# A change to a kernel

A Trainium2 kernel in raw Bass. Each change is traced through the code before it is run; then its result is given, and at the end why.

## The inputs

From the reference program:

~~~python
D_MODEL = 1024
BATCH = 1
SEQ = 512
DEPTH = 2
N_MIXERS = 2
QK_DIM = 64
V_DIM = 2 * QK_DIM
N_HEADS = D_MODEL // V_DIM
ROPE_DIM = QK_DIM // 4
ROPE_THETA = 500000.0
Q_BLOCK = 128
POOL_WINDOWS = (2, 4, 8, 16)
N_POOL_GROUPS = len(POOL_WINDOWS)
POOL_GROUP = D_MODEL // N_POOL_GROUPS
D_FF = 4 * D_MODEL
EPS = 1e-6
LAMBDA_STD = 0.1
kernel_name = "hybrid_diffattn_multiscale_pool_encoder"
_drawn_inputs = setup_inputs
def setup_inputs(seed: int = 0) -> dict:
    key = jax.random.key(seed)
    ks = jax.random.split(key, 20)
    n_attn = (DEPTH + N_MIXERS - 1) // N_MIXERS
    n_pool = DEPTH // N_MIXERS
    f32 = jnp.float32
    nrm = lambda k, shape, s: jax.random.normal(k, shape, f32) * s
    x = jax.random.normal(ks[0], (BATCH, SEQ, D_MODEL), f32)
    offsets = jax.random.randint(ks[1], (BATCH, 1), 0, 4096, dtype=jnp.int32)
    positions = (offsets + jnp.arange(SEQ, dtype=jnp.int32)[None, :]).astype(jnp.int32)
    return {
        "x": x,
        "positions": positions,
        "norm_mix": 1.0 + nrm(ks[2], (DEPTH, D_MODEL), 0.05),
        "norm_mlp": 1.0 + nrm(ks[3], (DEPTH, D_MODEL), 0.05),
        "attn_w_qkv": nrm(ks[4], (n_attn, D_MODEL, 3 * D_MODEL), D_MODEL ** -0.5),
        "attn_w_o": nrm(ks[5], (n_attn, N_HEADS * V_DIM, D_MODEL), (N_HEADS * V_DIM) ** -0.5),
        "attn_q_gain": 1.0 + nrm(ks[6], (n_attn, QK_DIM), 0.05),
        "attn_k_gain": 1.0 + nrm(ks[7], (n_attn, QK_DIM), 0.05),
        "attn_lam_q1": nrm(ks[8], (n_attn, QK_DIM), LAMBDA_STD),
        "attn_lam_k1": nrm(ks[9], (n_attn, QK_DIM), LAMBDA_STD),
        "attn_lam_q2": nrm(ks[10], (n_attn, QK_DIM), LAMBDA_STD),
        "attn_lam_k2": nrm(ks[11], (n_attn, QK_DIM), LAMBDA_STD),
        "attn_sub_gain": 1.0 + nrm(ks[12], (n_attn, V_DIM), 0.05),
        "pool_w": nrm(ks[13], (n_pool, N_POOL_GROUPS, POOL_GROUP, POOL_GROUP), POOL_GROUP ** -0.5),
        "pool_scale": 0.5 + nrm(ks[14], (n_pool, D_MODEL), 0.05),
        "mlp_w1": nrm(ks[15], (DEPTH, D_MODEL, D_FF), D_MODEL ** -0.5),
        "mlp_w2": nrm(ks[16], (DEPTH, D_FF, D_MODEL), D_FF ** -0.5),
    }
def setup_inputs(seed=0):
    import zlib
    import numpy as np
    out = dict(_drawn_inputs(seed))
    spreads = {}
    factors = {'attn_lam_k1': 8.0, 'attn_lam_q2': 8.0}
    for name, (base, spread) in spreads.items():
        noise = np.random.default_rng([zlib.crc32(name.encode()), seed]).standard_normal(out[name].shape)
        drawn = base * np.exp(spread * noise) if base else spread * noise
        out[name] = __import__('jax').numpy.asarray(drawn.astype(out[name].dtype))
    for name, factor in factors.items():
        out[name] = (out[name] * factor).astype(out[name].dtype)
    return out
~~~

## The kernel

This version passes the check below. Parts that the changes do not touch are left out, as marked.

~~~python
import math
from contextlib import ExitStack
import numpy as np
import concourse.bass as bass
from concourse import mybir
F32 = mybir.dt.float32
F32R = mybir.dt.float32r
I32 = mybir.dt.int32
ALU = mybir.AluOpType
ACT = mybir.ActivationFunctionType
AX = mybir.AxisListType
P = 128
D = 1024
S = 512
DFF = 4096
QK = 64
VD = 128
NH = D // VD
ROPE = QK // 4
# ... lines 20 to 23 left out
GW = D // NG
EPS = 1e-6
NC = D // P
NT = S // P
BANK = 512
SLAB = 8 * BANK
PIECE = SLAB // 4
FB = 512
NB = DFF // FB
CH = FB // P
LAMBDA_INIT = 0.8 - 0.6 * math.exp(-0.3 * 0)
PAD = max(WINDOWS) // 2
BW = P + 2 * PAD
# ... lines 37 to 53 stand in the diff
MLP1 = POOLS + 1
NSLAB = MLP1 + 2 * NB
MLP_SLAB = (MLP0, MLP1)
Y_MLP = (16, 16 + 8 * NB)
def build_trunk(nc, x, positions, norm_mix, norm_mlp, w_qkv, w_o, q_gain, k_gain, lam_q1, lam_k1,
                lam_q2, lam_k2, sub_gain, pool_w, pool_scale, w1, w2, out):
    ctx = ExitStack()
    with ctx:
        cursor = [-(-nc.sbuf_base // 32) * 32]
        def at(name, shape, dt, offset):
# ... lines 64 to 69 left out
        def sb(name, shape, dt=F32):
            t = at(name, shape, dt, cursor[0])
            cursor[0] += size(shape)
            return t
# ... lines 74 to 77 left out
        def inside(base, *wanted):
            made = []
            for name, shape, dt in wanted:
                made.append(at(name, shape, dt, base))
                base += size(shape)
            return made
        def sem(name):
            return ctx.enter_context(nc.semaphore(name))
        raw = [sb(f"raw{k}", [P, PIECE]) for k in range(4)]
        w_hi = [sb(f"w_hi{k}", [P, SLAB], F32R) for k in range(2)]
        w_lo = [sb(f"w_lo{k}", [P, SLAB], F32R) for k in range(2)]
        x_region = region(16)
        (xT,) = inside(x_region, ("xT", [P, NC, S], F32))
        h_region = region(32)
# ... lines 92 to 101 stand in the diff
            qk_region, ("uT_hi", [P, CH, S], F32R), ("uT_lo", [P, CH, S], F32R),
            ("z", [P, 2, S], F32), ("zz", [P, 2, S], F32), ("r_bc", [P, S], F32),
            ("nsum", [P, S], F32), ("nsq", [P, 2, S], F32))
        zn_hi, zn_lo = inside(qk_region, ("zn_hi", [P, 2, NT, GW], F32R), ("zn_lo", [P, 2, NT, GW], F32R))
# ... lines 106 to 115 stand in the diff
            ("lam_in", [P, 4, QK], F32), ("lam_t", [P, 2, QK], F32), ("ropet", [P, 16, NT * HALF], F32))
        band_f, band, inv_cnt = inside(
            scratch, ("band_f", [P, NG, NT, BW], F32), ("band", [P, NG, NT, BW], F32R),
            ("inv_cnt", [P, NG, S], F32))
        qs0, qs1, qsq0, qsq1, rt0, rt1 = inside(
# ... lines 121 to 126 stand in the diff
        rope_s = [sb(f"rope_s{n}", [P, NT, ROPE]) for n in "qk"]
        minus_half = sb("minus_half", [P, 8])
        gcol = sb("gcol", [P, 4, NC])
        qk_col = sb("qk_col", [P, 2])
        sub_col = sb("sub_col", [P, 1])
# ... lines 132 to 138 left out
        qk_r = sb("qk_r", [P, 2, 8])
        nmax = sb("nmax", [P, 2, 2])
        lsum = sb("lsum", [P, 2, 2])
# ... lines 142 to 147 stand in the diff
        o_rl = sb("o_rl", [P, NT])
        posi = sb("posi", [P, NT], I32)
        posf = sb("posf", [P, NT])
        rope_g = sb("rope_g", [P, 2, ROPE])
        assert cursor[0] <= nc.sbuf_usable_end, (cursor[0], nc.sbuf_usable_end)
        bank = [ctx.enter_context(nc.psum_tensor(f"bank{k}", [P, BANK], F32)) for k in range(8)]
# ... lines 154 to 160 left out
        w_lo_done = sem("w_lo_done")
        consts = sem("consts")
        cols_filled = sem("cols_filled")
        cols_ready = sem("cols_ready")
        sq_done = sem("sq_done")
        v_done = sem("v_done")
        r_done = sem("r_done")
        hn_done = sem("hn_done")
# ... lines 169 to 175 stand in the diff
        proj_done = sem("proj_done")
        qk_copied = sem("qk_copied")
        qk_squared = sem("qk_squared")
        qk_v_done = sem("qk_v_done")
        qk_r_done = sem("qk_r_done")
        qk_ready = sem("qk_ready")
        v_hi_done = sem("v_hi_done")
        v_lo_done = sem("v_lo_done")
# ... lines 184 to 210 stand in the diff
        n_lo = sem("n_lo")
        n_squared = sem("n_squared")
# ... lines 213 to 234 left out
        def wait_used(eng, s):
# ... lines 236 to 239 left out
            elif s < MLP0:
                eng.wait_ge(y_ready, NC * (s - WO0 + 1))
            elif s == POOLS:
                eng.wait_ge(zn_ready, NG)
            else:
                layer = int(s > POOLS)
                j, down = divmod(s - MLP_SLAB[layer], 2)
                if down:
                    eng.wait_ge(y_ready, Y_MLP[layer] + NC * (j + 1))
                else:
# ... lines 250 to 255 stand in the diff
                return w_qkv.rearrange("(c p) n -> p c n", p=P)[:, 2 * k:2 * k + 2, n0:n0 + BANK]
            if slab < MLP0:
# ... lines 258 to 266 left out
        def _(sp):
# ... lines 268 to 304 left out
        def _(pool):
            g = nc.gpsimd
            links = [0]
            def link(ins):
                links[0] += 1
                ins.then_inc(pool_chain, 1)
                pool.wait_ge(pool_chain, links[0])
            g.memset(minus_half[:], -0.5).then_inc(consts, 1)
            g.memset(ones[:], 1.0).then_inc(consts, 1)
# ... lines 314 to 316 left out
            pool.wait_ge(consts, 1)
            for t in range(NT):
# ... lines 319 to 354 stand in the diff
                    if c == 0:
                        if m:
                            pool.wait_ge(n_stat, m)
                        continue
                    first = nsq[:, 0, :] if c == 1 else nsum[:]
                    if c >= 2:
                        pool.wait_ge(n_summed, (NC - 1) * m + c - 1)
                    g.tensor_tensor(nsum[:], first, nsq[:, c % 2, :], ALU.add).then_inc(n_summed, 1)
# ... lines 363 to 387 left out
        def _(act):
# ... lines 389 to 428 left out
            with nc.allow_non_contiguous_dma("gains as columns, a few KB"):
# ... lines 430 to 434 left out
                act.dma_start(sub_col[:], sub_gain.rearrange("(p a) -> p a", a=1)).then_inc(gains_loaded, 16)
                for n, col in enumerate((norm_mlp[0], norm_mix[1], norm_mlp[1], pool_scale)):
                    act.dma_start(gcol[:, n, :], col.rearrange("(c p) -> p c", p=P)).then_inc(gains_loaded, 16)
            def qk_copy(n, src, tile):
                act.wait_ge(proj_done, tile + 1)
# ... lines 440 to 448 stand in the diff
                    tile = NT * s + t
# ... lines 450 to 528 stand in the diff
                        .then_inc(n_hi, 1)
                for c in range(NC):
                    if m or c >= 2:
                        act.wait_ge(n_summed, (NC - 1) * m + (max(1, c - 2) if c >= 2 else 0))
                    a.activation(nsq[:, c % 2, :], xT[:, c, :], ACT.Square).then_inc(n_squared, 1)
            def spread_copy(m):
                act.wait_ge(n_spread, m + 1)
                a.activation(r_bc[:], bank[6][:], ACT.Copy).then_inc(n_rbc, 1)
# ... lines 537 to 549 left out
            def down_phase(s, slot, b, width=PIECE):
                for k in range(4):
                    split_hi(s + 1, k, 1 - slot, width, free=lambda: act.wait_ge(h1_ready, b * CH + CH))
# ... lines 553 to 583 left out
        def _(dve):
            v = nc.vector
            links = [0]
            def link(ins):
                links[0] += 1
                ins.then_inc(dve_chain, 1)
                dve.wait_ge(dve_chain, links[0])
# ... lines 591 to 606 left out
            def split_lo(s, k, slot, width=PIECE):
                if isinstance(s, int):
                    dve.wait_ge(w_hi_done, 4 * s + k + 1)
                else:
                    dve.wait_ge(w_hi_done, s * 4 + (k + 1))
                cols = slice(k * width, (k + 1) * width)
                v.tensor_tensor(w_lo[slot][:, cols], raw[k][:, 0:width], f32(w_hi[slot][:, cols]), ALU.subtract)\
                    .then_inc(w_lo_done, 1)
# ... lines 615 to 625 left out
            T = [ropet[:, n, :] for n in range(16)]
# ... lines 627 to 689 left out
            def qk_sum(n):
                dve.wait_ge(qk_squared, n + 1)
                if n >= 2:
                    dve.wait_ge(qk_r_done, n - 1)
                link(v.tensor_reduce(qk_ss[:, n % 2, :], qsq[n % 2][:].rearrange("p (g d) -> p g d", d=QK), AX.X, ALU.add))
                v.tensor_scalar(qk_v[:, n % 2, :], qk_ss[:, n % 2, :], 1.0 / QK, EPS, ALU.mult, ALU.add)\
                    .then_inc(qk_v_done, 1)
            def qk_norm(n):
                half, which, t = n // 8, n // 4 % 2, n % 4
                dve.wait_ge(qk_r_done, n + 1)
                full, turn = [P, 4, 2, QK], [P, 4, 2, ROPE]
                r = qk_r[:, n % 2, :].rearrange("p (h m) -> p h m", m=2).unsqueeze(3).to_broadcast(full)
                cos_t = rope_c[which][:, t, :].unsqueeze(1).unsqueeze(1).to_broadcast(turn)
                sin_t = rope_s[which][:, t, :].unsqueeze(1).unsqueeze(1).to_broadcast(turn)
                dst = qkn[:, 4 * half:4 * half + 4, which, t, :].rearrange("p h (m d) -> p h m d", m=2)
                link(v.tensor_tensor(dst, qs[n % 2][:].rearrange("p (h m d) -> p h m d", h=4, m=2), r, ALU.mult))
                rc, rs = (rt[k][:].rearrange("p (h m) d -> p h m d", m=2) for k in range(2))
                link(v.tensor_tensor(rc, dst[:, :, :, 0:ROPE], cos_t, ALU.mult))
                link(v.tensor_tensor(rs, dst[:, :, :, 0:ROPE], sin_t, ALU.mult))
# ... lines 709 to 717 stand in the diff
                    if PROJ[s][0] < 2:
                        qk_sum(n)
                        split_lo(s + 1, t, (s + 1) % 2)
# ... lines 721 to 734 stand in the diff
                    dve.wait_ge(exp_done, 2 * (i - 1))
                for m in range(2):
                    last = v.tensor_reduce(nmax[:, i % 2, m:m + 1], bank[2 * (i % 2) + m][:], AX.X, ALU.max,
                                           negate=True)
                last.then_inc(max_done, 1)
            def combine(i):
                q = i % 2
                dve.wait_ge(exp_done, 2 * i + 2)
                link(v.reciprocal(rl[:, q, :], lsum[:, q, :]))
                v.tensor_copy(rl0[:, i:i + 1], rl[:, q, 0:1])
                link(v.scalar_tensor_tensor(mixc[:, q, :], lsum[:, q, 0:1], neg_lam[:, 0:1], rl[:, q, 1:2],
# ... lines 746 to 799 stand in the diff
                        split_lo(s + 1, k, 1 - slot, width)
# ... lines 801 to 807 stand in the diff
                    v.scalar_tensor_tensor(hT_lo[:, c, :], xT[:, c, :], gcol[:, m, c:c + 1], f32(hT_hi[:, c, :]),
                                           ALU.mult, ALU.subtract).then_inc(n_lo, 1)
            def norm_v(m):
                dve.wait_ge(n_stat, m + 1)
                v.tensor_scalar(st_v[:, 0:NT], bank[7][:, 0:NT], 1.0 / D, EPS, ALU.mult, ALU.add).then_inc(n_v, 1)
            def norm_diag(m, n):
                dve.wait_ge(n_r, m + 1)
                v.tensor_tensor(z[:, 0, :].rearrange("p (t q) -> p t q", t=NT), ident[:].unsqueeze(1).to_broadcast([P, NT, P]),
                                st_r[:, 0:NT].unsqueeze(2).to_broadcast([P, NT, P]), ALU.mult).then_inc(n_diag, 1)
# ... lines 817 to 869 left out
        def _(pe):
            def mm(o, lhsT, rhs, start=False, stop=False, **kw):
                return nc.tensor.matmul(o, lhsT, rhs, start=start, stop=stop, **kw)
            def three(o, lh, ll, rh, rl_, start, stop):
                mm(o, lh, rh, start=start)
                mm(o, lh, rl_)
                return mm(o, ll, rh, stop=stop)
            pe.wait_ge(consts, 3)
            def turn_hn(t):
                pe.wait_ge(hn_done, t + 1)
                for half in range(2):
# ... lines 881 to 883 left out
                    for c in range(4):
                        last = nc.tensor.transpose(bank[4 + n % 4][:, c * P:(c + 1) * P],
# ... lines 886 to 889 left out
            def project(tile, dst, halves=(0, 1)):
                s, t = divmod(tile, NT)
                hi, lo = w_hi[s % 2], w_lo[s % 2]
                for c in range(NC // 2 * halves[0], NC // 2 * (halves[-1] + 1)):
                    if t == 0 and c % 2 == 0:
                        pe.wait_ge(w_lo_done, 4 * s + c // 2 + 1)
                    if s == 0 and c % 4 == 0:
                        pe.wait_ge(h_lo_done, 2 * t + c // 4 + 1)
                    cols = slice(t * P, (t + 1) * P)
                    last = three(dst[:], hT_hi[:, c, cols], hT_lo[:, c, cols],
                                 hi[:, c * BANK:(c + 1) * BANK], lo[:, c * BANK:(c + 1) * BANK],
# ... lines 901 to 935 stand in the diff
                    g = f - 2
                    if 0 <= g < F_V:
                        pe.wait_ge(qk_copied, 2 * NT + g + 1)
                    elif F_V <= g < F_WO:
                        pe.wait_ge(v_lo_done, NT + g - F_V + 1)
                    elif F_WO <= g < F_X:
                        pe.wait_ge(y_added, g - F_WO + 1)
                    elif g >= F_X:
                        pe.wait_ge(x_added, g - F_X + 1)
                if f < F_WO:
                    project(NT * AHEAD + f, dst, (half,))
                elif f < F_X:
                    c = f - F_WO
# ... lines 949 to 955 stand in the diff
                    if half:
                        last.then_inc(y_ready, 1)
                else:
                    c = f - F_X
                    for t in (2 * half, 2 * half + 1):
                        if c == 0:
                            pe.wait_ge(x_again_loaded[t], 16)
# ... lines 963 to 1009 stand in the diff
                        for c in (2 * pair, 2 * pair + 1):
                            if ks[0] == 0:
                                if not isinstance(y0, int) or y0 + c >= 4:
                                    pe.wait_ge(y_added, y0 + (c - 3))
                            for k in ks:
                                if pair == 0 and c == 0:
                                    pe.wait_ge(w_lo_done, first_w + (k + 1))
                                    rhs_wait(k)
                                cols = slice(k * D + c * P, k * D + (c + 1) * P)
                                last = three(bank[4 + c % 4][:], w_hi[slot][:, cols], w_lo[slot][:, cols],
                                             rhs_hi(k), rhs_lo(k), k == 0, k == 3)
                            if ks[0] == 3:
                                last.then_inc(y_ready, 1)
            def up(slot, b, first_w, between=None, first=False):
                for f in range(CH):
                    if not first:
                        pe.wait_ge(z_done, b * CH + (f - 3))
                    for c in range(NC):
                        if f == 0 and c % 2 == 0:
                            pe.wait_ge(w_lo_done, first_w + (c // 2 + 1))
                        if f == 0 and between is not None:
                            between(c)
                        cols = slice(c * FB + f * P, c * FB + (f + 1) * P)
                        last = three(bank[f][:], w_hi[slot][:, cols], w_lo[slot][:, cols], hT_hi[:, c, :], hT_lo[:, c, :],
# ... lines 1034 to 1044 stand in the diff
                    last = mm(bank[7][:, t:t + 1], nsum[:, t * P:(t + 1) * P], ones[:, 0:1], start=True, stop=True)
                last.then_inc(n_stat, 1)
            def spread(n):
                pe.wait_ge(n_diag, n + 1)
                mm(bank[6][:], ones[:], z[:, 0, :], start=True, stop=True).then_inc(n_spread, 1)
# ... lines 1050 to 1119 left out
def kernel(**inputs):
# ... lines 1121 to 1128 left out
        args.append(ap[0] if name in _ONE_LAYER else ap)
    args.append(nc.dram_tensor("out", (1, S, D), F32, kind="ExternalOutput").ap())
# ... lines 1131 to 1133 left out
~~~

## The check

Each version is built for the chip and then run in the instruction-level simulator with its race detector on. The run must end, and the outputs must be finite and agree with the reference within bounds. A version can fail by a data race, a semaphore race, a deadlock, NaN or inf, wrong values, a read of memory that it has not written, or a refusal by the build. The simulator fills memory that was never written with NaN and refuses most reads of bytes that still belong to an earlier tile.

## Change 1, to the kernel above

~~~diff
--- before.py
+++ after.py
@@ -37,17 +37,35 @@
 STEPS = NH * NT
 PROJ = ((0, 0), (1, 0), (2, 0), (0, 1), (1, 1), (2, 1))
 AHEAD = 3
-F_V, F_WO, F_X, F_END = 8, 12, 20, 28
+F_V, F_WO, F_X = 8, 12, 20
 def filler_steps():
-    at = {(u // 2, u % 2): u * 13 // 16 for u in range(2 * F_V)}
-    at |= {(8, 0): 13, (8, 1): 14, (9, 0): 15, (9, 1): 16, (10, 0): 19, (10, 1): 19, (11, 0): 20, (11, 1): 21}
-    at |= {(F_WO + k, u): (22, 23, 25, 26, 27, 29, 30, 31)[k] for k in range(NC) for u in range(2)}
-    at |= {(F_X + k, u): STEPS + 1 + k // 2 for k in range(NC) for u in range(2)}
+    at = {(u // 2, u % 2): u * 11 // 16 for u in range(2 * F_V)}
+    at |= {(F_V + u // 2, u % 2): 11 + u * 7 // 8 for u in range(2 * (F_WO - F_V))}
+    at |= {(F_WO, 0): 18, (F_WO + 1, 0): 19, (F_WO, 1): 22, (F_WO + 1, 1): 22}
+    at |= {(F_WO + 2 + u // 2, u % 2): 23 + u * 11 // 12 for u in range(2 * (NC - 2))}
+    at |= {(F_X + k, u): STEPS + 2 + k // 3 for k in range(NC) for u in range(2)}
     return at
 FILL = filler_steps()
-TAKE = {f: FILL[f, 1] + 1 for f in range(F_V)} | {8: 18, 9: 19, 10: 20, 11: 22}
-SPLIT = {4: (0, 1, 3, 4), 5: (6, 8, 10, 12), 6: (14, 16, 18, 20), 7: (23, 25, 27, 29)}
-LAST = STEPS + 7
+TAKE = {f: FILL[f, 1] + 1 for f in range(F_X)}
+SPLIT = {4: (0, 1, 2, 3), 5: (6, 7, 8, 9), 6: (11, 12, 13, 14), 7: (19, 21, 23, 25)}
+LAST = STEPS + 6
+def turns():
+    seq = [(-1, "q", 0), (-1, "k", 0)]
+    for i in range(2, LAST):
+        h, phase = divmod(i, NT)
+        if i - 2 < STEPS:
+            seq.append((i, "map", i - 2))
+        if phase == 1 and h + 1 < NH:
+            seq.append((i, "q", h + 1))
+        if phase == 2 and h + 1 < NH:
+            seq.append((i, "k", h + 1))
+        if phase == 0 and 0 <= h - 2 < NH:
+            seq.append((i, "o", h - 2))
+    seq.insert(2, (1, "q", 1))
+    return seq
+TURNS = turns()
+TURN_NO = {(what, n): k for k, (_, what, n) in enumerate(TURNS)}
+EXTRA = {step: (what, n) for step, what, n in TURNS if what != "map" and step >= 0}
 WO0 = 6
 MLP0 = WO0 + 2
 POOLS = MLP0 + 2 * NB
@@ -92,10 +110,9 @@
         qk_region = region(32)
         v_region = region(16)
         scratch = region(34)
-        qkT_hi = [sb(f"{n}T_hi", [P, S], F32R) for n in "qk"]
-        qkT_lo = [sb(f"{n}T_lo", [P, S], F32R) for n in "qk"]
+        qkT0 = [sb(f"qkT{part}0", [P, 2, S], F32R) for part in ("_hi", "_lo")]
         hT_hi, hT_lo = inside(h_region, ("hT_hi", [P, NC, S], F32R), ("hT_lo", [P, NC, S], F32R))
-        (x_again,) = inside(h_region, ("x_again", [P, NT, D], F32))
+        x_again, y_part = inside(h_region, ("x_again", [P, NT, D], F32), ("y_part", [P, NC, S], F32))
         (qkn,) = inside(qk_region, ("qkn", [P, NH, 2, NT, P], F32))
         oT = inside(qk_region, *[(f"oT{h}", [P, 2, S], F32R) for h in range(NH)])
         uT_hi, uT_lo, z, zz, r_bc, nsum, nsq = inside(
@@ -106,10 +123,12 @@
         (onat,) = inside(qk_region, ("onat", [P, 4, NT, P], F32))
         v_hi, v_lo = inside(v_region, ("v_hi", [P, NT, BANK], F32R), ("v_lo", [P, NT, BANK], F32R))
         (x_nat,) = inside(v_region, ("x_nat", [P, NT, D], F32))
-        aT_hi, aT_lo, p0, p1, a_raw, oc, osq, odiag = inside(
-            scratch, ("aT_hi", [P, NT, S], F32R), ("aT_lo", [P, NT, S], F32R),
-            ("p0", [P, 2, S], F32), ("p1", [P, 2, S], F32), ("a_raw", [P, 2, S], F32),
-            ("oc", [P, S], F32), ("osq", [P, S], F32), ("odiag", [P, NT, P], F32))
+        aT_hi, aT_lo, p0, p1, turn_raw, oc, osq, qkT1_hi, qkT1_lo = inside(
+            scratch, ("aT_hi", [P, 2, S], F32R), ("aT_lo", [P, 2, S], F32R),
+            ("p0", [P, 2, S], F32), ("p1", [P, 2, S], F32), ("turn_raw", [P, 2, S], F32),
+            ("oc", [P, 2, S], F32), ("osq", [P, S], F32),
+            ("qkT1_hi", [P, 2, S], F32R), ("qkT1_lo", [P, 2, S], F32R))
+        qkT_hi, qkT_lo = [qkT0[0], qkT1_hi], [qkT0[1], qkT1_lo]
         probs = [p0, p1]
         hn, g_bc, lam_in, lam_t, ropet = inside(
             scratch, ("hn", [P, 2, D], F32), ("g_bc", [P, D], F32),
@@ -121,6 +140,8 @@
             x_region, ("qs0", [P, S], F32), ("qs1", [P, S], F32), ("qsq0", [P, S], F32), ("qsq1", [P, S], F32),
             ("rt0", [P, 2 * NT, ROPE], F32), ("rt1", [P, 2 * NT, ROPE], F32))
         qs, qsq, rt = [qs0, qs1], [qsq0, qsq1], [rt0, rt1]
+        v2_hi, v2_lo = inside(x_region, ("v2_hi", [P, NT, BANK], F32R), ("v2_lo", [P, NT, BANK], F32R))
+        val_hi, val_lo = [v_hi, v2_hi], [v_lo, v2_lo]
         ident = sb("ident", [P, P])
         ones = sb("ones", [P, P])
         rope_c = [sb(f"rope_c{n}", [P, NT, ROPE]) for n in "qk"]
@@ -142,6 +163,7 @@
         rl = sb("rl", [P, 2, 2])
         mixc = sb("mixc", [P, 2, 1])
         rl0 = sb("rl0", [P, NH * NT])
+        o_ss = sb("o_ss", [P, NT])
         o_sq = sb("o_sq", [P, NT])
         o_v = sb("o_v", [P, NT])
         o_r = sb("o_r", [P, NT])
@@ -169,7 +191,6 @@
         x_turned = sem("x_turned")
         x_added = sem("x_added")
         x_again_loaded = [sem(f"x_again_loaded{k}") for k in range(NT)]
-        aT_copied = sem("aT_copied")
         hn_turned = sem("hn_turned")
         h_hi_done = sem("h_hi_done")
         h_lo_done = sem("h_lo_done")
@@ -184,27 +205,20 @@
         rope_dve = sem("rope_dve")
         rope_act = sem("rope_act")
         lam_exp = sem("lam_exp")
-        qk_turned = sem("qk_turned")
-        qkT_hi_done = sem("qkT_hi_done")
-        qkT_lo_done = sem("qkT_lo_done")
         scored = sem("scored")
         max_done = sem("max_done")
         exp_done = sem("exp_done")
         a_done = sem("a_done")
-        a_turned = sem("a_turned")
-        aT_hi_done = sem("aT_hi_done")
-        aT_lo_done = sem("aT_lo_done")
+        turned = sem("turned")
+        turn_hi_done = sem("turn_hi_done")
+        turn_kept = sem("turn_kept")
+        turn_lo_done = sem("turn_lo_done")
         pv_done = sem("pv_done")
         o_copied = sem("o_copied")
         o_squared = sem("o_squared")
-        o_summed = sem("o_summed")
         o_v_done = sem("o_v_done")
         o_r_done = sem("o_r_done")
-        o_diag_done = sem("o_diag_done")
-        o_spread = sem("o_spread")
         o_normed = sem("o_normed")
-        oT_hi_done = sem("oT_hi_done")
-        oT_lo_done = sem("oT_lo_done")
         y_ready = sem("y_ready")
         y_added = sem("y_added")
         n_hi = sem("n_hi")
@@ -250,6 +264,12 @@
                     eng.wait_ge(h1_ready, CH * (NB * layer + j + 1))
         def f32(ap):
             return ap.bitcast(F32)
+        def turn_dst(what, n):
+            if what == "map":
+                return aT_hi[:, n % 2, :], aT_lo[:, n % 2, :]
+            if what == "o":
+                return oT[n][:, 0, :], oT[n][:, 1, :]
+            return qkT_hi[n % 2][:, "qk".index(what), :], qkT_lo[n % 2][:, "qk".index(what), :]
         def piece(slab, k):
             if slab < WO0:
                 n0 = PROJ[slab][0] * D + PROJ[slab][1] * BANK
@@ -319,36 +339,52 @@
                 pool.wait_ge(v_done, t + 1)
                 g.tensor_tensor(st_r[:, t:t + 1], st_v[:, t:t + 1], minus_half[:, 0:1], ALU.pow)\
                     .then_inc(r_done, 1)
-            def qk_root(n):
+            def qk_square(n):
                 pool.wait_ge(qk_copied, n + 1)
                 if n >= 2:
                     pool.wait_ge(qk_v_done, n - 1)
                 g.tensor_tensor(qsq[n % 2][:], qs[n % 2][:], qs[n % 2][:], ALU.mult).then_inc(qk_squared, 1)
+            def qk_root(n):
                 pool.wait_ge(qk_v_done, n + 1)
                 if n >= 2:
                     pool.wait_ge(qk_ready, n - 1)
                 g.tensor_tensor(qk_r[:, n % 2, :], qk_v[:, n % 2, :], minus_half[:], ALU.pow)\
                     .then_inc(qk_r_done, 1)
+            def turn_lo(what, n):
+                k = TURN_NO[what, n]
+                hi, lo = turn_dst(what, n)
+                pool.wait_ge(turn_kept, k + 1)
+                g.tensor_tensor(lo, turn_raw[:, k % 2, :], f32(hi), ALU.subtract).then_inc(turn_lo_done, 1)
             for n in range(2 * NT):
+                qk_square(n)
                 qk_root(n)
-            for i in range(LAST):
-                if 2 <= i < STEPS + 2:
-                    t = (i - 2) % NT
-                    pool.wait_ge(aT_copied, i - 1)
-                    g.tensor_tensor(aT_lo[:, :, t * P:(t + 1) * P], a_raw[:, i % 2, :].rearrange("p (k t) -> p k t", k=NT),
-                                    f32(aT_hi[:, :, t * P:(t + 1) * P]), ALU.subtract).then_inc(aT_lo_done, 1)
-                for f in range(F_V):
-                    if TAKE[f] == i:
-                        qk_root(2 * NT + f)
+            turn_lo("q", 0)
+            turn_lo("k", 0)
+            for i in range(LAST + 1):
+                if i - 1 in EXTRA:
+                    turn_lo(*EXTRA[i - 1])
                 if i >= 7 and (i - 7) % NT == 0:
                     h = (i - 7) // NT
+                    pool.wait_ge(o_copied, h + 1)
+                    if h:
+                        pool.wait_ge(o_v_done, h)
+                    g.tensor_tensor(osq[:], oc[:, h % 2, :], oc[:, h % 2, :], ALU.mult).then_inc(o_squared, 1)
+                if i >= 8 and (i - 8) % NT == 0:
+                    h = (i - 8) // NT
                     pool.wait_ge(o_v_done, h + 1)
                     link(g.tensor_tensor(o_r[:], o_v[:], minus_half[:, 0:NT], ALU.pow))
                     link(g.tensor_tensor(o_rl[:], o_r[:], rl0[:, NT * h:NT * h + NT], ALU.mult))
-                    if h:
-                        pool.wait_ge(o_spread, h)
-                    g.tensor_tensor(odiag[:], ident[:].unsqueeze(1).to_broadcast([P, NT, P]),
-                                    o_rl[:].unsqueeze(2).to_broadcast([P, NT, P]), ALU.mult).then_inc(o_diag_done, 1)
+                    o_tile = oc[:, h % 2, :].rearrange("p (t d) -> p t d", t=NT)
+                    g.tensor_tensor(o_tile, o_tile, o_rl[:].unsqueeze(2).to_broadcast([P, NT, VD]), ALU.mult)\
+                        .then_inc(o_normed, 1)
+                if 2 <= i < STEPS + 2:
+                    turn_lo("map", i - 2)
+                for f in range(F_V):
+                    if TAKE[f] + 1 == i:
+                        qk_root(2 * NT + f)
+                for f in range(F_V):
+                    if TAKE[f] == i:
+                        qk_square(2 * NT + f)
             def norm(m):
                 for c in range(NC):
                     pool.wait_ge(n_squared, NC * m + c + 1)
@@ -440,9 +476,29 @@
                 if n >= 2:
                     act.wait_ge(qk_ready, n - 1)
                 a.activation(qs[n % 2][:], src[:], ACT.Copy).then_inc(qk_copied, 1)
-            def v_hi_part(t, src, tile):
+            def v_hi_part(half, t, src, tile):
                 act.wait_ge(proj_done, tile + 1)
-                a.activation(v_hi[:, t, :], src[:], ACT.Copy).then_inc(v_hi_done, 1)
+                if half:
+                    act.wait_ge(qk_ready, 4 * NT)
+                a.activation(val_hi[half][:, t, :], src[:], ACT.Copy).then_inc(v_hi_done, 1)
+            def keep_turn(what, n):
+                k = TURN_NO[what, n]
+                hi, _ = turn_dst(what, n)
+                act.wait_ge(turned, k + 1)
+                scale = 1.0
+                if what == "map":
+                    if n >= 2:
+                        act.wait_ge(pv_done, n - 1)
+                elif what == "o":
+                    scale = sub_col[:, 0:1]
+                else:
+                    if n >= 2:
+                        act.wait_ge(scored, NT * (n - 1))
+                    scale = qk_col[:, 0:1] if what == "q" else qk_col[:, 1:2]
+                a.activation(hi, bank[4][:], ACT.Copy, scale=scale).then_inc(turn_hi_done, 1)
+                if k >= 2:
+                    act.wait_ge(turn_lo_done, k - 1)
+                a.activation(turn_raw[:, k % 2, :], bank[4][:], ACT.Copy, scale=scale).then_inc(turn_kept, 1)
             for s in range(AHEAD):
                 for t in range(NT):
                     split_hi(s + 1, t, (s + 1) % 2)
@@ -450,79 +506,50 @@
                     if PROJ[s][0] < 2:
                         qk_copy(tile, bank[tile % 4], tile)
                     else:
-                        v_hi_part(t, bank[tile % 4], tile)
-            def qkT(h):
-                for n in range(2):
-                    act.wait_ge(qk_turned, 2 * h + n + 1)
-                    act.wait_ge(scored, NT * h) if h else None
-                    a.activation(qkT_hi[n][:], bank[n][:], ACT.Copy, scale=qk_col[:, n:n + 1])\
-                        .then_inc(qkT_hi_done, 1)
-            def map_part(i):
-                h, t = divmod(i, NT)
-                act.wait_ge(a_turned, i + 1)
-                if t == 0 and h:
-                    act.wait_ge(pv_done, h)
-                src = bank[4][:].rearrange("p (k t) -> p k t", k=NT)
-                a.activation(aT_hi[:, :, t * P:(t + 1) * P], src, ACT.Copy).then_inc(aT_hi_done, 1)
-                if i >= 2:
-                    act.wait_ge(aT_lo_done, i - 1)
-                a.activation(a_raw[:, i % 2, :], bank[4][:], ACT.Copy).then_inc(aT_copied, 1)
+                        v_hi_part(0, t, bank[tile % 4], tile)
+                        if t == 1:
+                            act.wait_ge(cols_ready, 1)
+                            keep_turn("q", 0)
+                        if t == 2:
+                            keep_turn("k", 0)
             def exps(i):
                 act.wait_ge(max_done, i + 1)
                 if i >= 2:
-                    act.wait_ge(a_turned, i - 1)
+                    act.wait_ge(turned, TURN_NO["map", i - 2] + 1)
                 for m in range(2):
                     a.activation(probs[i % 2][:, m, :], bank[2 * (i % 2) + m][:], ACT.Exp,
                                  bias=nmax[:, i % 2, m:m + 1],
                                  accum_out=lsum[:, i % 2, m:m + 1]).then_inc(exp_done, 1)
-            act.wait_ge(cols_ready, 1)
-            for i in range(LAST):
-                if i == TAKE[11]:
-                    v_hi_part(3, bank[7], NT * AHEAD + 11)
-                late = (i - 2) % NT == 0
-                if 2 <= i < STEPS + 2 and not late:
-                    map_part(i - 2)
+            for i in range(LAST + 1):
+                if i - 1 in EXTRA:
+                    keep_turn(*EXTRA[i - 1])
+                if i >= 7 and (i - 7) % NT == 0:
+                    h = (i - 7) // NT
+                    act.wait_ge(pv_done, NT * h + NT)
+                    if h >= 2:
+                        act.wait_ge(turned, TURN_NO["o", h - 2] + 1)
+                    a.activation(oc[:, h % 2, :], bank[5][:], ACT.Copy).then_inc(o_copied, 1)
+                if 2 <= i < STEPS + 2:
+                    keep_turn("map", i - 2)
                 if i < STEPS:
-                    if i % NT == 0:
-                        qkT(i // NT)
                     exps(i)
-                if 2 <= i < STEPS + 2 and late:
-                    map_part(i - 2)
-                if i >= 6 and (i - 6) % NT == 0 and (i - 6) // NT < NH:
-                    h = (i - 6) // NT
-                    act.wait_ge(pv_done, h + 1)
-                    if h:
-                        act.wait_ge(oT_lo_done, h)
-                        act.wait_ge(o_summed, h)
-                    a.activation(oc[:], bank[5][:], ACT.Copy).then_inc(o_copied, 1)
-                    a.activation(osq[:], bank[5][:], ACT.Square).then_inc(o_squared, 1)
-                if i >= 9 and (i - 9) % NT == 0 and (i - 9) // NT < NH:
-                    h = (i - 9) // NT
-                    act.wait_ge(o_normed, h + 1)
-                    a.activation(oT[h][:, 0, :], oc[:], ACT.Copy, scale=sub_col[:, 0:1]).then_inc(oT_hi_done, 1)
+                for f in range(F_X):
+                    if TAKE[f] == i and f < F_V:
+                        qk_copy(2 * NT + f, bank[6 + f % 2], NT * AHEAD + f)
+                    elif TAKE[f] == i and f < F_WO:
+                        v_hi_part(1, f - F_V, bank[6 + f % 2], NT * AHEAD + f)
+                    elif TAKE[f] == i:
+                        c = f - F_WO
+                        act.wait_ge(y_ready, c + 1)
+                        a.activation(y_part[:, c, :], bank[6 + f % 2][:], ACT.Copy).then_inc(y_added, 1)
                 for s, steps in SPLIT.items():
                     for k in range(4):
                         if steps[k] == i:
                             split_hi(s, k, s % 2)
-                for f in range(F_V):
-                    if TAKE[f] == i:
-                        qk_copy(2 * NT + f, bank[6 + f % 2], NT * AHEAD + f)
-                for f in (8, 9, 10):
-                    if TAKE[f] == i:
-                        act.wait_ge(pv_done, 4)
-                        v_hi_part(f - 8, bank[6 + f % 2], NT * AHEAD + f)
-                for c in range(NC):
-                    if FILL[F_WO + c, 1] == i:
-                        act.wait_ge(y_ready, c + 1)
-                        if c == 0:
-                            act.wait_ge(qk_ready, 16)
-                        a.activation(xT[:, c, :], bank[6 + c % 2][:], ACT.Copy).then_inc(y_added, 1)
             for k in range(4):
                 split_hi(MLP0, k, MLP0 % 2)
             def norm(m, before):
                 done, count = before
-                if m == 0:
-                    act.wait_ge(x_added, NC)
                 for c in range(NC):
                     act.wait_ge(done, count - NC + c + 1)
                     a.activation(hT_hi[:, c, :], xT[:, c, :], ACT.Copy, scale=gcol[:, m, c:c + 1])\
@@ -709,9 +736,10 @@
                 link(v.tensor_tensor(dst[:, :, :, 0:HALF], rc[:, :, :, 0:HALF], rs[:, :, :, HALF:ROPE], ALU.subtract))
                 last = v.tensor_tensor(dst[:, :, :, HALF:ROPE], rc[:, :, :, HALF:ROPE], rs[:, :, :, 0:HALF], ALU.add)
                 last.then_inc(qk_ready, 1)
-            def v_lo_part(t, n, src):
-                dve.wait_ge(v_hi_done, n + 1)
-                v.tensor_tensor(v_lo[:, t, :], src[:], f32(v_hi[:, t, :]), ALU.subtract).then_inc(v_lo_done, 1)
+            def v_lo_part(half, t, src):
+                dve.wait_ge(v_hi_done, NT * half + t + 1)
+                v.tensor_tensor(val_lo[half][:, t, :], src[:], f32(val_hi[half][:, t, :]), ALU.subtract)\
+                    .then_inc(v_lo_done, 1)
             for s in range(AHEAD):
                 for t in range(NT):
                     n = NT * s + t
@@ -721,14 +749,9 @@
                         qk_norm(n)
                     else:
                         split_lo(s + 1, t, (s + 1) % 2)
-                        v_lo_part(t, t, bank[n % 4])
+                        v_lo_part(0, t, bank[n % 4])
                 if s == 0:
                     finish_columns()
-            def qkT_lo_part(h):
-                for n in range(2):
-                    dve.wait_ge(qkT_hi_done, 2 * h + n + 1)
-                    v.scalar_tensor_tensor(qkT_lo[n][:], bank[n][:], qk_col[:, n:n + 1],
-                                           f32(qkT_hi[n][:]), ALU.mult, ALU.subtract).then_inc(qkT_lo_done, 1)
             def maxima(i):
                 dve.wait_ge(scored, i + 1)
                 if i >= 2:
@@ -746,54 +769,44 @@
                                             ALU.mult, ALU.mult))
                 v.scalar_tensor_tensor(probs[q][:, 0, :], probs[q][:, 1, :], mixc[:, q, :], probs[q][:, 0, :],
                                        ALU.mult, ALU.add).then_inc(a_done, 1)
-            for i in range(LAST):
-                if i == TAKE[11]:
-                    v_lo_part(3, NT + 3, bank[7])
-                if i < STEPS and i % NT:
+            for i in range(LAST + 1):
+                for f in range(F_V, F_WO):
+                    if TAKE[f] + 1 == i:
+                        v_lo_part(1, f - F_V, bank[6 + f % 2])
+                if i < STEPS:
                     maxima(i)
                 if 1 <= i <= STEPS:
                     combine(i - 1)
-                if i < STEPS and i % NT == 0:
-                    qkT_lo_part(i // NT)
-                    maxima(i)
                 if i >= 7 and (i - 7) % NT == 0:
                     h = (i - 7) // NT
                     mine = rl0[:, NT * h:NT * h + NT]
-                    dve.wait_ge(o_summed, h + 1)
                     link(v.tensor_tensor(o_sq[:], mine, mine, ALU.mult))
-                    link(v.tensor_tensor(o_sq[:], bank[5][:, 0:NT], o_sq[:], ALU.mult))
+                    dve.wait_ge(o_squared, h + 1)
+                    link(v.tensor_reduce(o_ss[:], osq[:].rearrange("p (t d) -> p t d", t=NT), AX.X, ALU.add))
+                    link(v.tensor_tensor(o_sq[:], o_ss[:], o_sq[:], ALU.mult))
+                    if h:
+                        dve.wait_ge(o_normed, h)
                     v.tensor_scalar(o_v[:], o_sq[:], 1.0 / VD, EPS, ALU.mult, ALU.add).then_inc(o_v_done, 1)
-                if i >= 9 and (i - 9) % NT == 0 and (i - 9) // NT < NH:
-                    h = (i - 9) // NT
-                    dve.wait_ge(o_spread, h + 1)
-                    v.tensor_tensor(oc[:], oc[:], bank[5][:], ALU.mult).then_inc(o_normed, 1)
-                if i >= 10 and (i - 10) % NT == 0 and (i - 10) // NT < NH:
-                    h = (i - 10) // NT
-                    dve.wait_ge(oT_hi_done, h + 1)
-                    v.scalar_tensor_tensor(oT[h][:, 1, :], oc[:], sub_col[:, 0:1], f32(oT[h][:, 0, :]),
-                                           ALU.mult, ALU.subtract).then_inc(oT_lo_done, 1)
+                for f in range(F_V):
+                    if TAKE[f] + 1 == i:
+                        qk_sum(2 * NT + f)
+                    if TAKE[f] + 2 == i:
+                        qk_norm(2 * NT + f)
                 for s, steps in SPLIT.items():
                     for k in range(4):
-                        if steps[k] == i:
+                        if steps[k] + 1 == i:
                             split_lo(s, k, s % 2)
-                for f in range(F_V):
-                    if TAKE[f] == i:
-                        qk_sum(2 * NT + f)
-                    if TAKE[f] + 1 == i:
-                        qk_norm(2 * NT + f)
-                for f in (8, 9, 10):
-                    if TAKE[f] == i:
-                        v_lo_part(f - 8, NT + f - 8, bank[6 + f % 2])
                 for c in range(NC):
-                    if FILL[F_X + c, 1] == i:
-                        if c == 0:
-                            dve.wait_ge(y_added, NC)
+                    if FILL[F_X + c, 1] + 1 == i:
+                        dve.wait_ge(y_added, c + 1)
                         dve.wait_ge(x_turned, c + 1)
-                        v.tensor_tensor(xT[:, c, :], xT[:, c, :], bank[6 + c % 2][:], ALU.add).then_inc(x_added, 1)
-            def add_y(t, c, src):
+                        v.tensor_tensor(y_part[:, c, :], y_part[:, c, :], bank[6 + c % 2][:], ALU.add)\
+                            .then_inc(x_added, 1)
+            def add_y(t, c, src, old=None):
+                old = xT if old is None else old
                 dve.wait_ge(y_ready, t + 1)
                 dve.wait_ge(y_added, t - (NC - 1))
-                v.tensor_tensor(xT[:, c, :], xT[:, c, :], src, ALU.add).then_inc(y_added, 1)
+                v.tensor_tensor(xT[:, c, :], old[:, c, :], src, ALU.add).then_inc(y_added, 1)
             def down_phase(s, slot, y0, width=PIECE, last=False):
                 for k in range(4):
                     if not last:
@@ -801,7 +814,11 @@
                     for c in (2 * k, 2 * k + 1):
                         add_y(y0 + c, c, bank[4 + c % 4][:])
             dve.wait_ge(x_added, NC)
-            down_phase(MLP0 - 1, (MLP0 - 1) % 2, NC)
+            dve.wait_ge(pv_done, STEPS)
+            for k in range(4):
+                split_lo(MLP0, k, MLP0 % 2)
+                for c in (2 * k, 2 * k + 1):
+                    add_y(NC + c, c, bank[c % 4][:], y_part)
             def norm_lo(m):
                 for c in range(NC):
                     dve.wait_ge(n_hi, NC * m + c + 1)
@@ -901,35 +918,60 @@
                                  c == 0, c == NC - 1)
                 if halves[-1] == 1:
                     last.then_inc(proj_done, 1)
+            def turn(what, n):
+                k = TURN_NO[what, n]
+                if what == "map":
+                    pe.wait_ge(a_done, n + 1)
+                    src = [probs[n % 2][:, 0, t * P:(t + 1) * P] for t in range(NT)]
+                elif what == "o":
+                    pe.wait_ge(o_normed, n + 1)
+                    src = [oc[:, n % 2, t * P:(t + 1) * P] for t in range(NT)]
+                else:
+                    which = "qk".index(what)
+                    pe.wait_ge(qk_ready, 2 * NT * (n // (NH // 2)) + NT * which + NT)
+                    src = [qkn[:, n, which, t, :] for t in range(NT)]
+                if k:
+                    pe.wait_ge(turn_kept, k)
+                else:
+                    pe.wait_ge(h_lo_done, 2 * NT)
+                for t in range(NT):
+                    last = nc.tensor.transpose(bank[4][:, t * P:(t + 1) * P], src[t], ident[:])
+                last.then_inc(turned, 1)
             for tile in range(NT * AHEAD):
                 if tile >= 4:
                     pe.wait_ge(qk_copied, tile - 3)
                 project(tile, bank[tile % 4])
-            def turn_qk(h):
-                for n in range(2):
-                    for t in range(NT):
-                        last = nc.tensor.transpose(bank[n][:, t * P:(t + 1) * P], qkn[:, h, n, t, :], ident[:])
-                    last.then_inc(qk_turned, 1)
+                if tile == 2 * NT + 1:
+                    turn("q", 0)
+                if tile == 2 * NT + 2:
+                    turn("k", 0)
             def scores(i):
-                t = i % NT
+                h, t = divmod(i, NT)
+                hi, lo = qkT_hi[h % 2], qkT_lo[h % 2]
                 if t == 0:
-                    pe.wait_ge(qkT_lo_done, i // 2 + 2)
+                    pe.wait_ge(turn_lo_done, TURN_NO["k", h] + 1)
                 if i >= 2:
                     pe.wait_ge(exp_done, 2 * (i - 1))
                 cols = slice(t * P, (t + 1) * P)
-                for n, (lhs, rhs) in enumerate(((qkT_hi[0], qkT_hi[1]), (qkT_hi[0], qkT_lo[1]), (qkT_lo[0], qkT_hi[1]))):
+                for n, (lhs, rhs) in enumerate(((hi, hi), (hi, lo), (lo, hi))):
                     for m in range(2):
                         rows = slice(m * QK, (m + 1) * QK)
-                        last = mm(bank[2 * (i % 2) + m][:], lhs[rows, cols], rhs[rows, :], start=n == 0, stop=n == 2)
+                        last = mm(bank[2 * (i % 2) + m][:], lhs[rows, 0, cols], rhs[rows, 1, :], start=n == 0, stop=n == 2)
                 last.then_inc(scored, 1)
-            def turn_map(i):
-                pe.wait_ge(a_done, i + 1)
-                if i:
-                    pe.wait_ge(aT_copied, i)
+            def values(i):
+                h, t = divmod(i, NT)
+                half = h // (NH // 2)
+                pe.wait_ge(turn_lo_done, TURN_NO["map", i] + 1)
+                if t == 0:
+                    pe.wait_ge(v_lo_done, NT * (half + 1))
+                    if h:
+                        pe.wait_ge(o_copied, h)
+                cols = slice(h % 4 * VD, (h % 4 + 1) * VD)
                 for k in range(NT):
-                    last = nc.tensor.transpose(bank[4][:, k * P:(k + 1) * P], probs[i % 2][:, 0, k * P:(k + 1) * P],
-                                               ident[:])
-                last.then_inc(a_turned, 1)
+                    keys = slice(k * P, (k + 1) * P)
+                    last = three(bank[5][:, t * P:(t + 1) * P], aT_hi[:, i % 2, keys], aT_lo[:, i % 2, keys],
+                                 val_hi[half][:, k, cols], val_lo[half][:, k, cols], k == 0, k == NT - 1)
+                last.then_inc(pv_done, 1)
             def filler(f, half):
                 dst = bank[6 + f % 2]
                 if half == 0:
@@ -949,7 +991,7 @@
                     for k in (2 * half, 2 * half + 1):
                         if c == 0:
                             pe.wait_ge(w_lo_done, 4 * WO0 + k + 1)
-                            pe.wait_ge(oT_lo_done, k + 1)
+                            pe.wait_ge(turn_lo_done, TURN_NO["o", k] + 1)
                         cols = slice(k * D + c * P, k * D + (c + 1) * P)
                         last = three(dst[:], w_hi[WO0 % 2][:, cols], w_lo[WO0 % 2][:, cols], oT[k][:, 0, :],
                                      oT[k][:, 1, :], k == 0, k == 3)
@@ -963,47 +1005,38 @@
                         last = nc.tensor.transpose(dst[:, t * P:(t + 1) * P], x_again[:, t, c * P:(c + 1) * P], ident[:])
                     if half:
                         last.then_inc(x_turned, 1)
-            pe.wait_ge(h_lo_done, 2 * NT)
+            def w_o_rest(cs, ks):
+                s = WO0 + 1
+                for c in cs:
+                    if ks[0] == 0 and c >= 4:
+                        pe.wait_ge(y_added, NC + c - 3)
+                    for k in ks:
+                        if c == 0:
+                            pe.wait_ge(w_lo_done, 4 * s + k + 1)
+                            pe.wait_ge(turn_lo_done, TURN_NO["o", 4 + k] + 1)
+                        cols = slice(k * D + c * P, k * D + (c + 1) * P)
+                        last = three(bank[c % 4][:], w_hi[s % 2][:, cols], w_lo[s % 2][:, cols], oT[4 + k][:, 0, :],
+                                     oT[4 + k][:, 1, :], k == 0, k == 3)
+                    if ks[-1] == 3:
+                        last.then_inc(y_ready, 1)
             pe.wait_ge(v_lo_done, NT)
             for i in range(LAST):
-                first = i % NT == 0
-                if i < STEPS and first:
-                    pe.wait_ge(qk_ready, 2 * NT if i < STEPS // 2 else 4 * NT)
-                    if i:
-                        pe.wait_ge(exp_done, 2 * (i - 1))
-                    turn_qk(i // NT)
-                if i < STEPS and not first:
+                now = [part for part, step in FILL.items() if step == i]
+                if i < STEPS:
                     scores(i)
                 if 2 <= i < STEPS + 2:
-                    turn_map(i - 2)
-                if i >= 6 and (i - 6) % NT == 0 and (i - 6) // NT < NH:
-                    h = (i - 6) // NT
-                    pe.wait_ge(aT_lo_done, NT * h + NT)
-                    if h:
-                        pe.wait_ge(o_normed, h)
-                    if h == NH // 2:
-                        pe.wait_ge(v_lo_done, 2 * NT)
-                    cols = slice(h % 4 * VD, (h % 4 + 1) * VD)
-                    for k in range(NT):
-                        last = three(bank[5][:], v_hi[:, k, cols], v_lo[:, k, cols], aT_hi[:, k, :], aT_lo[:, k, :],
-                                     k == 0, k == NT - 1)
-                    last.then_inc(pv_done, 1)
-                if i >= 7 and (i - 7) % NT == 0 and (i - 7) // NT < NH:
-                    h = (i - 7) // NT
-                    pe.wait_ge(o_squared, h + 1)
-                    for t in range(NT):
-                        last = mm(bank[5][:, t:t + 1], osq[:, t * P:(t + 1) * P], ones[:, 0:1], start=True, stop=True)
-                    last.then_inc(o_summed, 1)
-                if i >= 8 and (i - 8) % NT == 0 and (i - 8) // NT < NH:
-                    h = (i - 8) // NT
-                    pe.wait_ge(o_diag_done, h + 1)
-                    mm(bank[5][:], ones[:], odiag[:].rearrange("p t q -> p (t q)"), start=True, stop=True)\
-                        .then_inc(o_spread, 1)
-                for (f, half), step in FILL.items():
-                    if step == i:
-                        filler(f, half)
-                if i < STEPS and first:
-                    scores(i)
+                    turn("map", i - 2)
+                for part in now[:1]:
+                    filler(*part)
+                if 3 <= i < STEPS + 3:
+                    values(i - 3)
+                for part in now[1:]:
+                    filler(*part)
+                if i == STEPS + 3:
+                    pe.wait_ge(exp_done, 2 * STEPS)
+                    w_o_rest(range(4), (0, 1, 2))
+                if i in EXTRA:
+                    turn(*EXTRA[i])
             def down(slot, y0, rhs_hi, rhs_lo, first_w, rhs_wait):
                 for pair in range(NC // 2):
                     for ks in ((0, 1, 2), (3,)):
@@ -1034,11 +1067,9 @@
                                      c == 0, c == NC - 1)
                     last.then_inc(h1_ready, 1)
                     yield f
-            pe.wait_ge(aT_copied, STEPS)
-            pe.wait_ge(o_normed, NH)
-            pe.wait_ge(x_added, NC)
-            down((MLP0 - 1) % 2, NC, lambda k: oT[4 + k][:, 0, :], lambda k: oT[4 + k][:, 1, :],
-                 4 * (MLP0 - 1), lambda k: pe.wait_ge(oT_lo_done, 4 + k + 1))
+            w_o_rest(range(4), (3,))
+            w_o_rest(range(4, NC), (0, 1, 2, 3))
+            pe.wait_ge(turn_kept, len(TURNS))
             def stat(m):
                 pe.wait_ge(n_summed, (NC - 1) * (m + 1))
                 for t in range(NT):
~~~

### Trace

1. Hunks in order.
- Schedule constants: `F_X`, `FILL`, `TAKE`, `SPLIT`, `LAST`, and a new `TURNS` list with `TURN_NO` and `EXTRA`.
- Buffers: `qkT0`, `y_part` in h_region, a new scratch layout with `turn_raw` and `qkT1_*`, `v2_hi`/`v2_lo` in x_region, and a small `o_ss`.
- Semaphores: the separate turn semaphores become `turned`, `turn_hi_done`, `turn_kept`, `turn_lo_done`.
- `turn_dst` is a new helper.
- Pool: `qk_square` is split from `qk_root`; `turn_lo`, the `osq` square and the scaling of `oc` are added.
- ACT: `v_hi_part(half, ...)`, `keep_turn`, a reordered step loop, and the copy to `y_part`. `norm` loses its x_added wait.
- DVE: `v_lo_part(half, ...)`, a reordered step loop, and `add_y` with `old`.
- PE: `turn`, `scores`, `values`, `w_o_rest`, with banks 0 to 7 reassigned.

2. Space. In scratch, `aT_hi`, `aT_lo`, `p0`, `p1`, `turn_raw`, `oc`, `qkT1_hi`, `qkT1_lo` are [P,2,S] at 4 KiB each, which is 32 KiB. `osq` adds 2 KiB, giving exactly 34 KiB for `region(34)`. `qkT0` is 2 x 4 KiB, replacing 4 x 2 KiB. `x_again` and `y_part` are 16 + 16 = 32 KiB. `v2_hi` and `v2_lo` are 8 + 8 = 16 KiB. Everything fits.

3. Turn order. `TURNS` begins q0, k0, q1 (step 1), map 0 (step 2), k1 (step 2), map 1, map 2. PE at step i issues `turn("map", i - 2)` and then `turn(*EXTRA[i])`. ACT and Pool take `EXTRA[i - 1]` before map i-2, so at step 3 both take k1 and then map 1, matching the list. Step phases 0, 1 and 2 keep the `EXTRA` keys unique. The order agrees on all three engines.

4. Early turns. Could `turn("q", 0)` in bank 4 meet old work? It waits `h_lo_done` 2*NT = 8 and qk_ready 4. `turn_raw` starts at 16 KiB of scratch, while hn 8 + g_bc 4 + lam_in 1 + lam_t 0.5 + ropet 2 (HALF 8) end at 15.5 KiB. The k turn comes after tile 10 and needs qk_ready 8, supplied by DVE's `qk_norm(7)` ahead of its s = 2 work. Nothing is caught here.

5. `v2_hi` lies over qs0, qs1, qsq0, qsq1, and `v2_lo` covers rt0 and rt1. Could values land on live q/k scratch? ACT has `if half: act.wait_ge(qk_ready, 4 * NT)`, a wait for 16. `qk_ready` rises once per `qk_norm`: n = 0..7 in the first loop and n = 8..15 for fillers f = 0..7. So the wait needs the very last call, `qk_norm(15)`, to have finished. The memory is protected, but the position of that call now matters.

6. Step numbers by hand. `FILL[u//2, u%2] = u * 11 // 16` gives, for u = 1, 3, 5, 7, 9, 11, 13, 15: 0, 2, 3, 4, 6, 7, 8, 10. Hence `TAKE[0..7]` = 1, 3, 4, 5, 7, 8, 9, 11. For values, `11 + u * 7 // 8` at u = 1 is 11, so `TAKE[8]` = 12.

7. q/k filler, middle trip, f = 2 (TAKE 4). ACT copies in step 4 and Pool squares in step 4. DVE sums in step 5, Pool takes the root in step 5, and DVE norms in step 6. At DVE step 5 the norm of f = 1 comes before the sum of f = 2, as f ascends. Pool puts roots before squares. This chain advances.

8. Last trip, f = 7 (TAKE 11). ACT `qk_copy(15)` is in step 11, Pool `qk_square(15)` in step 11. DVE `qk_sum(15)` is in step 12 and Pool `qk_root(15)` in step 12. DVE `qk_norm(15)` is in step 13, by `if TAKE[f] + 2 == i`, so qk_ready cannot reach 16 before DVE is well into step 13.

9. First value trip, f = 8 (TAKE 12). ACT in step 12, after `exps(12)`, calls `v_hi_part(1, 0, ...)`, which stops at `wait_ge(qk_ready, 16)`. The question is whether DVE can reach `qk_norm(15)` while ACT stands there. DVE step 13 opens with:
`for f in range(F_V, F_WO): if TAKE[f] + 1 == i: v_lo_part(1, f - F_V, ...)`.
With TAKE[8] + 1 = 13 this calls `v_lo_part(1, 0)`, whose first line is `dve.wait_ge(v_hi_done, NT * half + t + 1)`, a wait for 5.

10. Values of `v_hi_done`. Half 0 gives 4 increments in the AHEAD loop. The fifth comes only from the ACT activation in `v_hi_part(1, 0)`, which sits behind the ACT wait for qk_ready 16. At that moment qk_ready is 15 at most, since `qk_norm(15)` follows in the same DVE step, after `v_lo_part`, `maxima` and `combine`.
The cycle is: ACT waits for DVE's `qk_norm(15)`; DVE stands at `v_lo_part(1, 0)` waiting for ACT's activation.

11. Could anything break the cycle? No other printed line increments `qk_ready` or `v_hi_done`. Each engine runs its own instruction stream in program order; the Trainium skill's architecture page gives every engine its own sequencer and program counter, with only semaphores between them. A wait earlier in DVE's stream therefore holds the later `qk_norm`. The numbers are build-time Python constants, so no schedule avoids this.

12. Does execution get as far as ACT step 12 and DVE step 13? DVE step 12 does `maxima(12)`, `combine(11)`, `qk_sum(15)` and `split_lo(6, 0, 0)`. These need scored 13 and exp_done 24, from PE step 12 and ACT step 11, qk_squared 16 and qk_r_done 14, from Pool steps 11 and 9, and w_hi_done 25, from ACT step 11. `exps(12)` comes before the stall in ACT. For head 0's output, PE `values(3)` is at step 6, the `oc` copy, square and `o_v` at step 7, and the Pool scaling at step 8, all in order. Nothing printed stops an engine sooner.

13. Remaining places. `hT_lo` chunk c lies exactly on `y_part` chunk c. DVE writes it after n_hi, which ACT raises only once y_added has counted that chunk's `add_y`. ACT's removed `x_added` wait in norm is covered by DVE's `dve.wait_ge(x_added, NC)` before any `add_y`. These lines come after the stall and close.

14. Weighing. No unordered access was found in the part that runs. The cycle between ACT step 12 and DVE step 13 is certain on every schedule and arrives about a third of the way through attention. The forecast is that the run stops there, with PE and Pool then starving behind ACT and DVE.

Verdict before the run: it deadlocks (chance of passing: 3 in 100).

### Result

The version deadlocked.

~~~text
DeadlockException: Deadlock detected!
simulate(): machine quiescent with 47 timeline(s) still parked — deadlock:
  core 0 I-1296: parked on SemWait { wait: SyncWait { sync_type: semaphore, id: 138, ant_name: Some("qk_ready"), wait_mode: sem_ge_imm, wait_value: Some(16), wait_reg: None }, receive_overhead_ns: 8 }
  core 0 I-204: parked on SemWait { wait: SyncWait { sync_type: semaphore, id: 116, ant_name: Some("w_lo_done"), wait_mode: sem_ge_imm, wait_value: Some(26), wait_reg: None }, receive_overhead_ns: 0 }
  core 0 I-2587: parked on SemWait { wait: SyncWait { sync_type: semaphore, id: 139, ant_name: Some("v_hi_done"), wait_mode: sem_ge_imm, wait_value: Some(5), wait_reg: None }, receive_overhead_ns: 7 }
  core 0 I-4439: parked on SemWait { wait: SyncWait { sync_type: semaphore, id: 150, ant_name: Some("turn_kept"), wait_mode: sem_ge_imm, wait_value: Some(21), wait_reg: None }, receive_overhead_ns: 29 }
[cut]
~~~

## Trying a fix

Steps 8 to 11 found it. I-1296, on `qk_ready` 16, is ACT in `v_hi_part(1, 0, ...)`; I-2587, on `v_hi_done` 5, is DVE in `v_lo_part(1, 0, ...)`. The repair must issue `qk_norm(15)` before that wait; moving the value loop keeps the guard on `v2_hi`.

~~~diff
--- before.py
+++ after.py
@@ -771,7 +771,4 @@
                                        ALU.mult, ALU.add).then_inc(a_done, 1)
             for i in range(LAST + 1):
-                for f in range(F_V, F_WO):
-                    if TAKE[f] + 1 == i:
-                        v_lo_part(1, f - F_V, bank[6 + f % 2])
                 if i < STEPS:
                     maxima(i)
@@ -793,4 +790,7 @@
                     if TAKE[f] + 2 == i:
                         qk_norm(2 * NT + f)
+                for f in range(F_V, F_WO):
+                    if TAKE[f] + 1 == i:
+                        v_lo_part(1, f - F_V, bank[6 + f % 2])
                 for s, steps in SPLIT.items():
                     for k in range(4):
~~~

In step 13 DVE needs `scored` 14, `exp_done` 26 and `qk_r_done` 16, all supplied before ACT's stall, so `qk_ready` reaches 16. The later `v_lo_done` has to serve `filler(10, 0)` in step 14, `filler(11, 0)` in step 16, `filler(12, 0)` in step 18, `filler(13, 0)` and `values(16)` in step 19; DVE's work ahead of it needs none of these. No bytes or counts change. The tail's steps 34 to 37 also advance by hand. The main risk is a race in code never yet run, or in left-out lines. Chance of passing: 82 in 100.

The patched version passed the check.

The run confirms that the reordered program ends without a reported race, with outputs within bounds; it was not run on a chip. The patch cures the cycle and keeps the guard on `v2_hi`. It gives up early issue: in steps 13, 15, 17 and 19 `v_lo_part` follows `maxima` and `combine`. "All supplied before ACT's stall" is not guaranteed for `scored` 14 and `qk_r_done` 16, which may arrive after ACT has stopped; PE and Pool still supply them, needing nothing queued behind the stall.

## Why change 1 failed

The deciding rule comes from the code's waits and from the Trainium skill's architecture page: each engine has its own stream, joined only by semaphores. A wait for the last increment of a series must not hold back work that the series' own engine waits for first, directly or through another engine.

Before the change the values stayed in `v_region`, so their copy had no such wait; `TAKE[8]` was 18, and DVE's norm of filler 7 came in step 14. A chip would hang too; not run.

The trace in hindsight. The forecast was right. Steps 8 to 10 decided it, by placing `qk_norm(15)` in DVE step 13 behind `v_lo_part(1, 0)`, and they hold. The starved engines of step 14 fit as well: map 11 on PE is the turn that needs 21 kept turns, and ACT makes the twenty-first in its step 13. Step 13 leans on left-out lines, since the call that hands `norm` its `before` argument is not printed; the passing run of the patched version reports no fault there. The first result also settles step 12: execution got as far as ACT step 12 and DVE step 13.

To carry over. When a buffer reuse adds a wait for the last of a series of increments, compute the step at which that last increment is issued, and check that its engine does not first wait, directly or through another engine, for work queued behind the new wait.
